# A change to a kernel

A Trainium2 kernel in Tile. Each change is traced through the code before it is run; then its result is given, and at the end why.

## The inputs

From the reference program:

~~~python
D_MODEL = 1024
BATCH = 1
SEQ = 512
DEPTH = 2
GRID_W = 64
CTX_LEN = 256
EPS = 1e-6
CONV_DIM = 512
CONV_WIDTH = 31
MLSTM_HEADS = 4
MLSTM_QK = 64
MLSTM_V = 128
MLSTM_CHUNK = 64
AB_SIZES = (CONV_DIM, CONV_DIM, MLSTM_HEADS * MLSTM_QK, MLSTM_HEADS * MLSTM_QK,
            MLSTM_HEADS * MLSTM_V, MLSTM_HEADS * MLSTM_V, 4 * MLSTM_HEADS)
AB_IN = sum(AB_SIZES)
AB_OUT = CONV_DIM + MLSTM_HEADS * MLSTM_V
MLA_HEADS = 16
MLA_Q_LORA = 512
MLA_KV_LORA = 256
MLA_NOPE = 64
MLA_ROPE = 32
MLA_V = 64
MLA_QK = MLA_NOPE + MLA_ROPE
MLA_IN = MLA_Q_LORA + MLA_KV_LORA + MLA_ROPE
ROPE_BASE = 10000.0
ATTN_BLOCK = 128
FFN_DIM = 2816
FFN_CONV_WIDTH = 3
DA_HEADS = 4
DA_HEAD_DIM = 64
DA_V_DIM = 2 * DA_HEAD_DIM
DA_QK = 2 * DA_HEADS * DA_HEAD_DIM
DA_WIDTH = DA_HEADS * DA_V_DIM
DIL_GROUPS = ((128, 1), (512, 4), (2048, 16))
DB_HEADS = 8
DB_HEAD_DIM = 64
DB_WIDTH = DB_HEADS * DB_HEAD_DIM
N_BRANCH = 2
FFN_HIDDEN = -(-8 * D_MODEL // (3 * 256)) * 256
Q_BLOCK = 128
def setup_inputs(seed=0):
    out = dict(first_inputs(seed))
    for name, value in second_inputs(seed + 1).items():
        if name != "x":
            out[name + "_2"] = value
    return out
def setup_inputs(seed=0):
    import zlib
    import numpy as np
    out = dict(_drawn_inputs(seed))
    spreads = {}
    factors = {'ab_ln_b': 4.162,
     'mla_q_norm': 8.0,
     'mla_q_gain': 8.0,
     'mla_k_gain': 8.0,
     'ffn_conv_b': 4.343}
    for name, (base, spread) in spreads.items():
        noise = np.random.default_rng([zlib.crc32(name.encode()), seed]).standard_normal(out[name].shape)
        drawn = base * np.exp(spread * noise) if base else spread * noise
        out[name] = jnp.asarray(drawn.astype(out[name].dtype))
    for name, factor in factors.items():
        out[name] = (out[name] * factor).astype(out[name].dtype)
    return out
~~~

## The kernel

This version passes the check below. Parts that the changes do not touch are left out, as marked.

~~~python
import math
from contextlib import ExitStack, contextmanager
from itertools import chain
import numpy as np
import concourse.bass as bass
import concourse.tile as tile
import concourse.bacc as bacc
from concourse import mybir
from concourse.bass_utils import run_bass_kernel_spmd
F32 = mybir.dt.float32
F32R = mybir.dt.float32r
AF = mybir.ActivationFunctionType
# ... lines 13 to 15 left out
P = 128
# ... lines 17 to 201 left out
class Prog:
    def __init__(self, tc, I, dbg=None):
        self.tc, self.nc, self.I = tc, tc.nc, I
        self.dbg = dbg
        self.pins = []
        self.pinned = False
        self.marks = []
        self.cnt = self.cols = self.owed = 0
# ... lines 210 to 215 left out
    def dump(self, name, aps):
        if self.dbg is None or name not in self.dbg:
            return
        for i, ap in enumerate(aps):
# ... lines 220 to 226 left out
    def ps(self, tag="mm"):
        self.cnt += 1
        return self.psp.tile([P, 512], F32, name=f"ps_{tag}_{self.cnt}", tag=tag)
# ... lines 230 to 234 left out
        self.nc.sync.dma_start(t[:, :n], src)
        return t
    def weights(self, src, n=WC, lo=None):
        r = self.raw(src, n)
        h = self.tl(self.wp, [P, WC], "whi", F32R)
        l = self.tl(self.wp, [P, WC], "wlo", F32R)
        self.nc.scalar.copy(h[:, :n], r[:, :n])
        (lo or self.nc.vector).tensor_tensor(l[:, :n], r[:, :n], h[:, :n].bitcast(F32), ALU.subtract)
        return h, l
    def split(self, *a, **k):
        self.split_g(*a, **k)()
    def split_g(self, hi, lo, src, scale=None, bias=None):
        nc = self.nc
        if bias is not None:
            nc.scalar.activation(hi, src, AF.Identity, bias=bias)
            return lambda: nc.vector.scalar_tensor_tensor(lo, src, bias, hi.bitcast(F32), ALU.add, ALU.subtract)
        if scale is not None:
            nc.scalar.activation(hi, src, AF.Copy, scale=scale)
            return lambda: nc.vector.scalar_tensor_tensor(lo, src, scale, hi.bitcast(F32), ALU.mult, ALU.subtract)
        nc.scalar.copy(hi, src)
        return lambda: nc.vector.tensor_tensor(lo, src, hi.bitcast(F32), ALU.subtract)
    def pin(self, ins):
        if self.pinned:
            self.tc.keep_in_program_order(ins)
        return ins
    def by_parts(self, parts, units, cost, make, factor, loop):
        left, each = iter(()), 0
        self.pinned = True
        for a, b in parts:
            t, at = 0, self.LOOP
            for u in units:
                t += cost(a, b) / 2400
                while at + each / 2 < t + 0.4 and next(left, 0) != 0:
                    at += each
                make(u, a, b)
                at = max(at, t + 0.4) + each / 3
            next(left, None)
            R = factor(a, b)
            for _ in left:
                pass
            left, each = loop(R, a, b), (b - a) * 1.13 / 256
        for _ in left:
            pass
        self.pinned = False
    LOOP = 4.0
    def mm3(self, out, a, b, first, last):
        mm = self.nc.tensor.matmul
        mm(out, a[0], b[0], start=first, stop=False)
        mm(out, a[0], b[1], start=False, stop=False)
        mm(out, a[1], b[0], start=False, stop=last)
    def pe(self, ins):
        self.last_pe = ins
# ... lines 287 to 295 stand in the diff
            self.run_t += x.shape[-1]
            if len(self.pins) > 1 and self.run_t >= self.pins[1][0]:
                self.pins.pop(0)
            t, ins = self.pins[0]
            if t + 12000 < self.run_t and not self.marks:
                self.pins = []
            elif t <= self.run_t:
                with self.tc.issue_after(ins.ins):
                    return self.nc.tensor.matmul(out, w, x, **k)
        return self.nc.tensor.matmul(out, w, x, **k)
    def fm_g(self, wts, rhs, segs, m=P, tag="mm", every=0):
        mm = self.mm
        outs = [self.ps(tag) for _ in segs]
        n = len(wts)
        for k, (wh, wl, c) in enumerate(wts):
            xh, xl = rhs[k]
            for (w, x, f, s) in (
                (wh, xh, k == 0, False), (wh, xl, False, False), (wl, xh, False, k == n - 1)
            ):
                for o, (lo, hi) in zip(outs, segs):
                    mm(o[:m, : hi - lo], w[:, c : c + m], x[:, lo:hi], start=f, stop=s)
            if every and (k + 1) % every == 0 and k + 1 < n:
                yield
        return outs
    def fmk_g(self, src, rhs, segs, tag="mm", every=0):
        wh, wl = self.weights(src)
        return (yield from self.fm_g([(wh, wl, P * k) for k in range(KD)], rhs, segs, P, tag, every))
    @staticmethod
    def whole(g):
        while True:
            try:
                next(g)
            except StopIteration as e:
                return e.value
    def fm(self, *a, **k):
        return self.whole(self.fm_g(*a, **k))
    def fmk(self, *a, **k):
        return self.whole(self.fmk_g(*a, **k))
    def tm(self, lhss, wts, n, tags=("mm",) * 2 + ("ml",) * 3 + ("st",)):
        mm = self.mm
        outs = [self.ps(t) for _, t in zip(lhss, tags)]
        for k, (wh, wl, c) in enumerate(wts):
            ws = slice(c, c + n)
            for o, lhs in zip(outs, lhss):
                ah, al = lhs[k]
                mm(o[:, :n], ah, wh[:, ws], start=(k == 0), stop=False)
                mm(o[:, :n], ah, wl[:, ws], start=False, stop=False)
                mm(o[:, :n], al, wh[:, ws], start=False, stop=(k == len(wts) - 1))
        return outs
    def rstd(self, blocks, dim, eps, name, more=None):
        nc = self.nc
        n = len(blocks)
        st = self.ps("st")
        for i, b in enumerate(blocks):
# ... lines 350 to 365 left out
    def over(self, cols, out, mat="I"):
        for i, c in enumerate(cols):
# ... lines 368 to 385 left out
    def factor(self, S, a, b):
        cols = [(i * P, i * P + P) for i in range((b - a) // P)]
        r = self.rstd([S[0][:, a + i : a + j] for i, j in cols], D, EPS, "x2", [S[1][:, i:j] for i, j in cols])
        one = self.last_mm
        R = self.ps("st")
        self.over([r[:, i : i + 1] for i in range(len(cols))], R)
        self.pins, self.run_t = [(self.PIN[0], one), (self.PIN[1], self.last_mm)], 0
# ... lines 393 to 407 left out
        ps = self.ps("ad")
# ... lines 409 to 429 left out
        ps = self.ps("ad")
# ... lines 431 to 456 left out
    def fill(self, us):
        self.owed += 2400 * us
        while self.owed > 0:
            if not self.step():
                self.owed = 0
    WAIT = 1
    def step(self):
        c = self.cols
        if next(self.side_work, 0) in (0, self.WAIT):
            return False
        self.owed -= self.cols - c
# ... lines 468 to 473 left out
    def first(self):
# ... lines 475 to 477 left out
        with tc.tile_pool(name="n0", bufs=2) as tp, tc.tile_pool(name="raw0", bufs=self.RAW0) as rp:
# ... lines 479 to 489 left out
            R = [self.ps("st") for _ in range(2)]
# ... lines 491 to 518 left out
        return hs, [[lat[i], c] for i, c in enumerate((ctx[0][:, :TC], ctx[1][:, :TC], ctx[0][:, TC:]))]
# ... lines 520 to 566 left out
    def mixer0(self, hs, made):
        nc, tc, I = self.nc, self.tc, self.I
        SEG = self.SEG
        with tc.tile_pool(name="m0a", bufs=1) as mp, tc.tile_pool(name="m0t", bufs=2) as tp:
            def pair():
# ... lines 572 to 583 left out
            def work():
# ... lines 585 to 587 left out
                for j in range(4):
                    if j == self.NORM:
                        yield from self.conv_norm(mp, accs, mixc)
                    t = pair()
# ... lines 592 to 600 left out
            for i in range(4):
                t = pair()
# ... lines 603 to 613 left out
            for tb, o in enumerate(os):
# ... lines 615 to 662 left out
    def conv_g(self, mp, j, hs, cw, made=None):
# ... lines 664 to 684 left out
        for c, w in enumerate(order):
# ... lines 686 to 703 left out
    def conv_norm(self, mp, accs, mix):
# ... lines 705 to 713 left out
        def both(cols):
            l, c = self.ps("st"), self.ps("st")
            self.over([cols[:, 2 + i : 3 + i] for i in range(4)], l)
            self.over([cols[:, i : i + 1] for i in range(2)], c)
            return l, c
        st = self.ps("st")
        for i, o in enumerate(offs):
# ... lines 721 to 757 left out
    def gates0(self, mp, tp, G16):
        nc = self.nc
        pt = self.ps("st")
        for tb in range(6):
            nc.tensor.transpose(pt[:, 16 * tb : 16 * tb + 16], G16[:, tb * P : tb * P + P], self.con("I")[:16, :16])
        gt = mp.tile([P, 6, 2, 2, 4], F32, name="gt")
        nc.scalar.copy(gt.rearrange("p t d x h -> p (t d x h)"), pt[:, :96])
# ... lines 765 to 788 left out
                o = self.ps("st")
# ... lines 790 to 806 left out
        for xi, src in enumerate((LI, LF, F_)):
            o = self.ps("st")
# ... lines 809 to 811 left out
        o = self.ps("st")
# ... lines 813 to 828 left out
    def mlstm(self, tp, q, k_, v1, gate, th):
# ... lines 830 to 834 left out
                l, c = self.ps("st"), self.ps("st")
# ... lines 836 to 845 left out
        for h in range(4):
# ... lines 847 to 850 left out
            for ib in range(6):
# ... lines 852 to 893 left out
                for d, (s, js) in enumerate(S):
# ... lines 895 to 908 left out
            def end(h=h, hs=hs, ss=ss):
                rs = self.rstd_of(ss, 6, 128, EPS, "l6")
                nc.vector.tensor_tensor(hs, hs, rs.unsqueeze(2).to_broadcast([P, 6, P]), ALU.mult)
                while len(th) <= h:
                    self.more(1)
                for (a, b), t in zip(self.SEG, th[h]):
                    pt = self.ps("st")
                    for i in range((b - a) // P):
                        nc.tensor.transpose(pt[:, i * P : i * P + P], hs[:, a // P + i, :], self.con("I"))
                    nc.vector.scalar_tensor_tensor(t, t, 1.0, pt[:, : b - a], ALU.add, ALU.mult)
        end()
    def conv_ffn(self, layer, hs, ctx, begin, sq, loop=None):
# ... lines 921 to 925 left out
        with tc.tile_pool(name=f"f{layer}", bufs=1) as fp:
# ... lines 927 to 933 left out
            for pi, kt in enumerate(PARTS):
# ... lines 935 to 992 left out
    def ffn_down(self, layer, hid, w, m2, segs, lo, after=None):
# ... lines 994 to 1008 left out
    def mixer1a(self, mp, hs):
        nc, tc, I = self.nc, self.tc, self.I
        SEG = self.SEG
        if True:
# ... lines 1013 to 1016 left out
            with tc.tile_pool(name="m1t", bufs=2) as tp, self.psums(5, 3):
                acc = self.tl(tp, [P, TA], "sqa")
                for k, os in enumerate(self.staged([I["m_ckv"][k] for k in range(2)], hs, True)):
# ... lines 1020 to 1029 left out
                pt = self.ps("st")
                for tb in range(6):
                    nc.tensor.transpose(pt[:, 32 * tb : 32 * tb + 32], kr[:, tb * P : tb * P + P], self.con("I")[:32, :32])
                k0 = self.tl(tp, [P, 6, 32], "k0")
                nc.scalar.copy(k0.rearrange("p t c -> p (t c)"), pt[:, :192])
# ... lines 1035 to 1038 left out
                for n in ("q", "k"):
                    tb_ = mp.tile([P, 4, 4, 16], F32, name=f"rt_{n}")
                    g = self.par(f"{n}_rope")
                    for i, (cs, lo) in enumerate((("mcos", 0), ("msin", 16), ("msin", 0), ("mcos", 16))):
# ... lines 1043 to 1053 left out
                    nc.vector.tensor_tensor(KR[:, 2:6, o : o + 16], KR[:, 2:6, o : o + 16], t1, op)
                acc = self.tl(tp, [P, TA], "sqa")
                for k in range(4):
                    (o,) = self.fmk(I["m_cq"][k], hs, SEG[:1])
                    self.split(cq[k][0], cq[k][1], o, scale=self.par("q_norm", k, k + 1))
                    if k == 0:
                        nc.scalar.activation(acc[:, :T], o, AF.Square)
                    else:
                        s = self.tl(tp, [P, TA], "sqt")
                        nc.scalar.activation(s[:, :T], o, AF.Square)
                        nc.gpsimd.tensor_tensor(acc[:, :T], acc[:, :T], s[:, :T], ALU.add)
                rq = self.rstd([acc[:, i * P : i * P + P] for i in range(4)], 512, EPS, "rq")
            self.lat = (cq, ckv, KR, krs, rc, rq, tabs)
    def mixer1b(self, m1, h2):
        nc, tc, I = self.nc, self.tc, self.I
        cq, ckv, KR, krs, rc, rq, tabs = self.lat
        if True:
            with tc.tile_pool(name="m1b", bufs=2) as tp, self.psums(2, 2, 2):
                new = [([], [], [], []) for _ in range(4)]
                turned = [([], []) for _ in range(4)]
                heads = [[] for _ in range(4)]
                nxt = []
                def make(qd):
                    q = self.mla_q(tp, qd, cq, rq, tabs["q"], *new[qd][2:])
                    kv = self.mla_kv(tp, qd, ckv, rc, KR, krs, *new[qd][:2])
                    if qd:
                        yield from q
                        yield from kv
                    else:
                        for n in (2, 1, 1, 1, 1):
                            for _ in range(n):
                                next(kv)
                            next(q, None)
                        nxt.append(make(1))
                        for _ in range(self.EARLY):
                            next(nxt[0])
                    yield from turn(qd, 0)
                def turn(qd, i):
                    return self.mla_turn(tp, new[qd][0], new[qd][2], 2 * i, turned[qd][i])
                def out(qd):
                    for mg in range(2):
                        w = self.weights(I["m_o"][mg * 4 + qd])
                        for di in range(4):
                            d = 4 * mg + di
                            (o,) = self.fm([(w[0], w[1], 512 * k + P * di) for k in range(2)], heads[qd], [(0, T)])
                            xs = self.xs(d, TC, TA)
                            nc.vector.scalar_tensor_tensor(xs, o, self.m(1, 2, d, 0), xs, ALU.mult, ALU.add)
                            yield
                def work():
                    for qd in range(4):
                        while self.at < qd:
                            yield self.WAIT
# ... lines 1106 to 1111 stand in the diff
                    for qd in range(4):
                        self.at = qd
                        for i in range(2):
                            self.until(lambda: len(turned[qd][i]) == 2)
                            if (qd, i) == (3, 0):
                                m1.close()
                                self.hp = h2.enter_context(tc.tile_pool(name="h2", bufs=16, side="right"))
# ... lines 1119 to 1132 stand in the diff
                ws = [self.weights(I["m_o"][mg * 4 + 3]) for mg in range(2)]
                st = self.turn(
                    1, 3, self.h_tiles(T), self.tl(tp, [P, TA], "p", bufs=4)[:, :T],
                    lambda: self.tl(tp, [P, 6, 256], "pT", bufs=3)[:, 0],
                )
                def unit(d, a, b):
                    w = ws[d // 4]
                    (o,) = self.fm([(w[0], w[1], 512 * k + P * (d % 4)) for k in range(2)], ohl, [(a - TC, b - TC)])
                    xs = self.xs(d, a, b)
                    self.pin(nc.vector.scalar_tensor_tensor(xs, o[:, : b - a], self.m(1, 2, d, 0), xs, ALU.mult, ALU.add))
                    self.turn_sq(st, d, a, b)
                self.by_parts(
                    [(TC + a, TC + b) for a, b in self.HALF], range(KD), lambda a, b: 6 * (b - a), unit,
                    lambda a, b: self.turn_factor(st, a, b), lambda R, a, b: self.turn_loop(st, R, a, b),
                )
                return st[2]
    EARLY = 3
    def mla_kv(self, tp, qd, ckv, rc, KR, krs, Ks, Vs):
        nc = self.nc
        w = self.weights(self.I["m_ukv"][qd])
        for tb in range(6):
            sl = slice(tb * P, tb * P + P)
            (o,) = self.tm([[(c[0][:, sl], c[1][:, sl]) for c in ckv]], [(w[0], w[1], 512 * k) for k in range(2)], 512)
            v = self.tl(tp, [P, 256], "V", bufs=12)
            nc.scalar.activation(v, o[:, 256:512], AF.Copy, scale=rc[:, tb : tb + 1])
            k = self.tl(tp, [P, 4, 96], "K", bufs=11)
            nc.vector.tensor_scalar_mul(
                k[:, :, 0:64], o[:, 0:256].rearrange("p (h c) -> p h c", h=4), rc[:, tb : tb + 1]
            )
            sq = self.tl(tp, [P, 4, 96], "qsq")
            nc.scalar.activation(sq[:, :, 0:64], k[:, :, 0:64], AF.Square)
            ss = self.small([P, 4], "kss")
            nc.vector.tensor_reduce(ss, sq[:, :, 0:64], AX.X, ALU.add)
            nc.vector.tensor_scalar(ss, ss, krs[:, tb : tb + 1], 1.0, ALU.add, ALU.mult)
            rk = self.rstd_of(ss, 4, 96, EPS, "k4")
            nc.gpsimd.tensor_tensor(k[:, :, 0:64], k[:, :, 0:64], rk.unsqueeze(2).to_broadcast([P, 4, 64]), ALU.mult)
            nc.gpsimd.tensor_tensor(
                k[:, :, 64:96], KR[:, tb].unsqueeze(1).to_broadcast([P, 4, 32]),
                rk.unsqueeze(2).to_broadcast([P, 4, 32]), ALU.mult,
            )
            Ks.append(k)
            Vs.append(v)
            yield
    def mla_q(self, tp, qd, cq, rq, tab, Qs, scs):
        nc = self.nc
        ws = [self.weights(self.I["m_uq"][qd * 2 + i], 768) for i in range(2)]
        for tb in range(4):
            sl = slice(tb * P, tb * P + P)
            (o,) = self.tm(
                [[(c[0][:, sl], c[1][:, sl]) for c in cq]],
                [(ws[k // 2][0], ws[k // 2][1], 384 * (k % 2)) for k in range(4)], 384,
            )
            q = self.tl(tp, [P, 4, 96], "Q", bufs=8)
            nc.scalar.activation(q.rearrange("p h c -> p (h c)"), o[:, :384], AF.Copy, scale=rq[:, tb : tb + 1])
            sq = self.tl(tp, [P, 4, 96], "qsq")
            nc.scalar.activation(sq, q, AF.Square)
            ss = self.small([P, 4], "kss")
            nc.vector.tensor_reduce(ss, sq, AX.X, ALU.add)
            r = self.rstd_of(ss, 4, 96, EPS, "k4")
            sc = self.tl(self.sm, [P, 2, 4], "qsc", bufs=8)
            nc.vector.tensor_scalar_mul(sc[:, 0], r, 96.0 ** -0.5)
            nc.vector.tensor_scalar_mul(sc[:, 1], r, -(96.0 ** -0.5))
            t = self.tl(tp, [P, 4, 4, 16], "rot", bufs=1)
            r1, r2 = q[:, :, 64:80], q[:, :, 80:96]
            for i, src in enumerate((r1, r2, r1, r2)):
                nc.gpsimd.tensor_tensor(t[:, i], src, tab[:, i, tb].unsqueeze(1).to_broadcast([P, 4, 16]), ALU.mult)
            nc.vector.tensor_tensor(r1, t[:, 0], t[:, 1], ALU.subtract)
            nc.vector.tensor_tensor(r2, t[:, 2], t[:, 3], ALU.add)
            Qs.append(q)
            scs.append(sc)
            yield
    def mla_turn(self, tp, K, Q, h0, out):
        nc = self.nc
        ident = self.con("I")
        for h in (h0, h0 + 1):
            kt = self.tl(tp, [96, TA], "kT", bufs=4)
            for a, n in ((0, 4), (4, 2)):
                pt = self.ps("st")
                for i in range(n):
                    nc.tensor.transpose(pt[:96, i * P : i * P + P], K[a + i][:, h, :], ident)
                dst, src = kt[:, a * P : (a + n) * P], pt[:96, : n * P]
                if a == 0:
# ... lines 1215 to 1229 stand in the diff
        kT, qT = turned
        h = 2 * pair + i
        qb = 2 * g + qi
        s = self.psp.two()
        for c in range(2):
            pe(nc.tensor.matmul(
                s[:, c, :384], qT[:, qb * P : qb * P + P], kT[:, c * 384 : c * 384 + 384], start=True, stop=True
            ))
        mx = self.small([P, 1], "mx")
        nc.vector.tensor_reduce(mx, s[:, :, :384], AX.XY, ALU.max)
        nb = self.small([P, 1], "nb")
        nc.vector.tensor_tensor(nb, mx, qs[qb][:, 1, h : h + 1], ALU.mult)
        p = self.tl(tp, [P, TA], "p", bufs=4)
        sm = self.small([P, 1], "sm")
        nc.scalar.activation(
            p.rearrange("p (c n) -> p c n", c=2), s[:, :, :384], AF.Exp, bias=nb, scale=qs[qb][:, 0, h : h + 1],
            accum_out=sm,
        )
        rs = self.small([P, 1], "rsm")
        nc.vector.reciprocal(rs, sm)
        nc.vector.tensor_scalar_mul(p, p, rs)
        yield
        if qi == 0:
            if i == 0:
# ... lines 1254 to 1261 stand in the diff
            src = pt[:, : n * P].rearrange("p (k q) -> p k q", k=n)
            if (a == 0) == (qi == 0):
                nc.vector.tensor_copy(dst, src)
            else:
                nc.scalar.copy(dst, src)
        yield
        if (i, qi) != (1, 1):
            return
        if g == 0:
            out.append([self.tl(tp, [P, T], "mo", F32R, bufs=8) for _ in range(2)])
        o = self.ps()[:, :256]
        for kb in range(6):
            for c in range(2):
                pe(nc.tensor.matmul(
                    o[64 * c : 64 * c + 64], V[kb][:, 128 * pair + 64 * c : 128 * pair + 64 * c + 64],
                    pTs[c][:, kb, :], start=(kb == 0), stop=(kb == 5),
# ... lines 1278 to 1283 stand in the diff
        return g, xg, tile2, sq
    def pre_x(self, st, k, a, b):
        self.pre_part(st, k, a - TC, b - TC)
    def pre_part(self, st, k, a, b):
        low = self.pre_g(st, k, a, b)
        self.pin(low())
    def pre_g(self, st, k, a, b):
        nc = self.nc
        g, xg, acc, sq = st
        x = self.xl[k][:, a:b]
        low = self.split_g(xg[k][0][:, a:b], xg[k][1][:, a:b], x, scale=self.par(g, k, k + 1))
        if k == 0:
            nc.scalar.activation(acc[:, a:b], x, AF.Square)
        else:
            s = sq()
            nc.scalar.activation(s[:, : b - a], x, AF.Square)
            self.pin(nc.gpsimd.tensor_tensor(acc[:, a:b], acc[:, a:b], s[:, : b - a], ALU.add))
        return low
    def post_loop(self, ys, R, g, a, b, after):
        nc = self.nc
        low = None
        after_last = int(g == "ffn_post1")
        for k in range(KD):
            y, x = ys[k][:, a:b], self.xl[k][:, a:b]
            self.pin(nc.vector.scalar_tensor_tensor(y, y, self.par(g, k, k + 1), R[:, : b - a], ALU.mult, ALU.mult))
            self.pin((nc.gpsimd if k in self.XP[after_last] else nc.vector).tensor_tensor(x, x, y, ALU.add))
            before, low = low, after(k, a, b)
            if before:
                self.pin(before())
            yield
        if low:
            self.pin(low())
    XP = ((), (0, 2, 4, 6))
    def make_R(self, acc):
        r = self.rstd([acc[:, i * P : i * P + P] for i in range(4)], D, EPS, "x4")
        Rp = self.ps("st")
        self.over([r[:, i : i + 1] for i in range(4)], Rp)
        R = self.tl(self.xgp, [P, T], "R", bufs=1)
        self.nc.scalar.copy(R, Rp)
        return R
    def rope(self, ap, ps):
        nc = self.nc
        out = self.tl(ap, [P, T], "qk", bufs=self.QK)
        nc.scalar.copy(out, ps)
        sw = self.tl(ap, [P, T], "rsw", bufs=3)
        for a in (0, 64):
            nc.scalar.dma_start(sw[a : a + 32], out[a + 32 : a + 64])
            nc.scalar.dma_start(sw[a + 32 : a + 64], out[a : a + 32])
        nc.vector.tensor_tensor(out, out, self.CR, ALU.mult)
        nc.gpsimd.tensor_tensor(sw, sw, self.SR, ALU.mult)
        nc.vector.tensor_tensor(out, out, sw, ALU.add)
        return out
    QK = 11
    def mixer2(self, l, xg, acc, after):
# ... lines 1338 to 1347 left out
        with tc.tile_pool(name=f"ma{l}", bufs=2) as ap:
# ... lines 1349 to 1376 left out
                return gt
            def gates(d):
                for i in range(2):
                    yield from project(I[f"d_gt{l}"][2 * d + i], gts[d], gate)
            def stack(h):
                self.until(lambda: len(dq[h]) == 2)
                return self.stack(ap, four(h % 2, F32R), *dq[h])
            srcs = [I[f"d_qk{l}"][i] for i in range(8)]
            qk = {}
            for i, (o,) in enumerate(self.staged(srcs[:3], xg)):
                dq[i // 2].append(rope(o))
            def work():
                yield from project(srcs[3], dq[1], rope)
                yield from self.values(ap, l, 0, xg, nat, r, 0, va)
                for i in range(4, 8):
                    yield from project(srcs[i], dq[i // 2], rope)
                yield from self.values(ap, l, 1, xg, win, r, 8, vw)
                yield from self.values(ap, l, 2, xg, cls, r, 4, v1)
                for i in range(24):
                    if i == 8:
                        yield from self.values(ap, l, 3, xg, cls, r, 4, v2)
                    yield from project(I[f"l_qk{l}"][i], lq[i // 6], rope)
                for d in range(3):
                    yield from gates(d)
            def units():
                for h in range(4):
                    for qb in range(4):
                        if (h, qb) == (3, 3):
                            self.until(lambda: len(lq[0]) == 6)
                        yield 1, self.FILL[0], self.diff_unit(ap, h, qb, qk[h], va, lam, of[h], sub)
                        if (h, qb) == (0, 1):
                            qk[1] = stack(1)
                        if qb == 3 and h < 2:
                            qk[h + 2] = stack(h + 2)
                        elif qb == 3:
                            t = four(h % 2)
                            if h == 2:
                                nc.sync.dma_start(t, I["dmask"])
                                qk["dm"] = t
                            else:
                                of.extend(t[:, i] for i in range(4))
                for hp in range(4):
                    pT = []
                    for u in range(8):
                        if u == self.READY:
                            self.until(lambda: hp == 3 or len(lq[hp + 1]) == 6)
                        yield 2, self.FILL[1 + (hp > 0)], self.dil_unit(
                            ap, hp, u // 4, u % 4, lq[hp], (vw, v1, v2), qk["dm"], of[4 + hp], pT
                        )
            self.side_work = work()
            self.owed = 0
# ... lines 1428 to 1434 stand in the diff
            S = [self.tl(ap, [P, T], "rsw", bufs=3), None]
            def made(o, d, a, b):
                self.add_sq(S, d, o, a, lambda: self.tl(ap, [P, T], "p", bufs=4))
                nc.scalar.copy(ys[d][:, a:b], o)
            for d in range(5):
                (o,) = self.fmk(I[f"d_wo{l}"][d], mg, [(0, T)])
                made(o, d, 0, T)
            ws = [self.weights(I[f"d_wo{l}"][d]) for d in range(5, KD)]
            st = self.pre(
                f"ffn_pre{l}", self.tl(ap, [P, T], "rsw", bufs=3), lambda: self.tl(ap, [P, T], "p", bufs=4)
            )
            def unit(d, a, b):
                w = ws[d - 5]
                (o,) = self.fm([(w[0], w[1], P * k) for k in range(KD)], mg, [(a, b)])
                made(o[:, : b - a], d, a, b)
            self.by_parts(
                self.HALF, range(5, KD), lambda a, b: 24 * (b - a), unit, lambda a, b: self.factor(S, a, b),
                lambda R, a, b: self.post_loop(ys, R, f"mix_post{l}", a, b, lambda *q: self.pre_g(st, *q)),
            )
            return after(*st[1:3])
    def until(self, cond):
        while not cond():
            self.step()
    def merge(self, ap, l, gates, gts, of):
        nc, I = self.nc, self.I
        o2 = []
        for k in range(8):
            tags = ("v", 12) if k < 6 else ("qk", self.QK)
            hl = [self.tl(ap, [P, T], tags[0], F32R, bufs=tags[1]) for _ in range(2)]
            self.split(hl[0], hl[1], of[k])
            o2.append(hl)
        lows = [self.tl(ap, [P, 4, T], "pT", F32R) for _ in range(2)]
        rest = self.tl(ap, [P, 4, T], "of", F32R, bufs=1)
        mg = []
        for d in range(KD):
            wh, wl = self.weights(I[f"d_wab{l}"][d])
            g = gts[d]
            for i in range(2):
                (q,) = self.fm([(wh, wl, P * k) for k in range(4 * i, 4 * i + 4)], o2[4 * i : 4 * i + 4], [(0, T)])
                nc.vector.scalar_tensor_tensor(g[i], g[i], 1.0, q, ALU.add, ALU.mult)
            nc.gpsimd.tensor_tensor(g[0], g[0], g[1], ALU.add)
            hl = [self.tl(ap, [P, T], "od", F32R, bufs=4) if d < 4 else rest[:, d - 4], lows[d // 4][:, d % 4]]
            self.split(hl[0], hl[1], g[0], scale=0.5)
            mg.append(hl)
            if d + 3 < KD:
                self.whole(gates(d + 3))
        return mg
    def lam(self, ap, l):
        nc = self.nc
        p = self.tl(ap, [P, 2, 2, 64], "p", bufs=4)
        nc.sync.dma_start(p.rearrange("p a b c -> p (a b c)"), self.I["lam"][l])
# ... lines 1486 to 1488 left out
        nc.vector.tensor_reduce(s, t, AX.X, ALU.add)
        nc.scalar.activation(s, s, AF.Exp)
        out = self.small([P, 1], "lam")
        init = 0.8 - 0.6 * math.exp(-0.3 * l)
        nc.vector.tensor_tensor(out, s[:, 1:2], s[:, 0:1], ALU.subtract)
        nc.vector.tensor_scalar_add(out, out, -init)
        return out
    def values(self, ap, l, vi, xg, blocks, r, r0, out):
        nc = self.nc
        mm = self.mm
        outs = [self.ps() for _ in blocks]
        for c in range(4):
            wh, wl = self.weights(self.I[f"d_v{l}"][4 * vi + c])
            for kk in range(2):
                k = 2 * c + kk
                ws = slice(512 * kk, 512 * kk + 512)
                for o, block in zip(outs, blocks):
                    xh, xl = block(xg[k][0]), block(xg[k][1])
                    mm(o, xh, wh[:, ws], start=(k == 0), stop=False)
                    mm(o, xh, wl[:, ws], start=False, stop=False)
                    mm(o, xl, wh[:, ws], start=False, stop=(k == KD - 1))
                if k < KD - 1:
                    yield
        for i, o in enumerate(outs):
            v = self.tl(ap, [P, T], "v", bufs=12)
            if i % 2:
                nc.scalar.activation(v, o, AF.Copy, scale=r[:, r0 + i : r0 + i + 1])
            else:
                nc.vector.tensor_scalar_mul(v, o, r[:, r0 + i : r0 + i + 1])
            out.append(v)
        yield
    def stack(self, ap, t, q, k):
        nc = self.nc
        halves = (slice(0, 64), slice(64, 128))
        def swapped(src):
            sw = self.tl(ap, [P, T], "rsw", bufs=3)
            for c, r in enumerate(halves):
                self.SWQ(sw[halves[1 - c]], src[r])
            return sw
        qt, kt = t[:, :2], t[:, 2:]
        kl = self.tl(ap, [P, T], "qk", F32R, bufs=self.QK)
        for src, to in ((k, kt), (q, qt)):
            sw = swapped(src)
            for c, r in enumerate(halves):
                nc.scalar.copy(to[r, c], src[r])
                o = halves[1 - c]
                if src is k:
                    nc.gpsimd.tensor_copy(to[o, c], sw[o])
                    nc.vector.tensor_tensor(kl[r], k[r], to[r, c].bitcast(F32), ALU.subtract)
                else:
                    nc.scalar.copy(to[o, c], sw[o])
                    nc.vector.tensor_tensor(to[o, c], sw[o], to[o, c].bitcast(F32), ALU.subtract)
# ... lines 1541 to 1548 stand in the diff
        def retire(fill):
            nonlocal late
# ... lines 1551 to 1556 stand in the diff
            late = u
# ... lines 1558 to 1564 stand in the diff
            self.fill(fill[0])
            if len(now) > ahead:
                retire(fill)
        while now:
            retire(fill)
        next(late, 0)
        self.marks, self.pins = [], []
    def diff_unit(self, ap, h, qb, qk, va, lam, of, sub):
        nc, pe = self.nc, self.pe
        mm, ident = nc.tensor.matmul, self.con("I")
        q, k, kl = qk
        sl = slice(qb * P, qb * P + P)
        sm = self.small([P, 2], "dsm")
        ps_, s_ = [], []
        for c in range(2):
            s = self.ps("st")
            s_.append(s)
            r = slice(64 * c, 64 * c + 64)
            pe(mm(s, q[:, c, sl], k[:, c], start=True, stop=False))
            pe(mm(s, q[r, c, sl], kl[r], start=False, stop=True))
            mx = self.small([P, 1], "mx")
            nc.vector.tensor_reduce(mx, s, AX.X, ALU.max)
            nc.vector.tensor_scalar_mul(mx, mx, -0.125)
            p = self.tl(ap, [P, T], "p", bufs=4)
            nc.scalar.activation(p, s, AF.Exp, bias=mx, scale=0.125, accum_out=sm[:, c : c + 1])
            ps_.append(p)
            if c == 0:
                yield
        rs = self.small([P, 2], "drs")
        nc.vector.reciprocal(rs, sm)
        nc.vector.tensor_tensor(rs[:, 1:2], rs[:, 1:2], lam, ALU.mult)
        nc.vector.tensor_scalar_mul(ps_[1], ps_[1], rs[:, 1:2])
        nc.vector.scalar_tensor_tensor(ps_[0], ps_[0], rs[:, 0:1], ps_[1], ALU.mult, ALU.add)
        yield
        if qb == 0:
            self.aT = self.tl(ap, [P, 4, 4, P], "pT")
            self.ss = self.small([P, 4], "dss")
        aT, ss = self.aT, self.ss
        for kb in range(4):
            pe(nc.tensor.transpose(s_[0][:, kb * P : kb * P + P], ps_[0][:, kb * P : kb * P + P], ident))
        nc.scalar.copy(aT[:, qb].rearrange("p k q -> p (k q)"), s_[0])
        yield
        self.until(lambda: len(va) == 4)
        o = s_[1][:, :P]
        for kb in range(4):
            pe(mm(o, aT[:, qb, kb], va[kb][:, h * P : h * P + P], start=(kb == 0), stop=(kb == 3)))
        nc.scalar.copy(of[:, sl], o)
        nc.scalar.activation(ps_[0][:, :P], o, AF.Square, accum_out=ss[:, qb : qb + 1])
        self.spare = s_[0]
        if qb < 3:
            return
        r = self.rstd_of(ss, 4, P, 1e-5, "d4")
# ... lines 1617 to 1619 left out
        pt = self.spare if h < 3 else self.ps("st")
        for i in range(4):
            pe(nc.tensor.transpose(pt[:, i * P : i * P + P], ov[:, i], ident))
        nc.scalar.activation(of, pt, AF.Copy, scale=sub)
    def dil_unit(self, ap, hp, c, b, t, vs, dm, of, pTs):
# ... lines 1625 to 1628 left out
        s = self.ps("st")
# ... lines 1630 to 1657 left out
        o = self.ps("st")
# ... lines 1659 to 1662 left out
        for w in range(4):
            for half in range(2):
                for c, h in enumerate(hs):
# ... lines 1666 to 1669 left out
        for b in range(4):
            for g in (1, 2):
                for c, h in enumerate(hs):
# ... lines 1673 to 1677 left out
    def ffn2(self, l, xg, acc, nxt, after):
        nc, tc, I = self.nc, self.tc, self.I
        R = self.make_R(acc)
        with tc.tile_pool(name=f"sf{l}", bufs=1) as fp, tc.tile_pool(name=f"st{l}", bufs=2) as tp:
# ... lines 1682 to 1717 left out
            for pi, kt in enumerate(PARTS):
# ... lines 1719 to 1737 left out
    def psums(self, mm, st, two=0, **more):
        return Psums(self, dict(mm=mm, st=st, two=two, **more))
    def run(self, out, stop=None):
# ... lines 1741 to 1743 left out
        with (
            tc.tile_pool(name="cons", bufs=1) as cp,
            tc.tile_pool(name="small", bufs=4) as self.sm,
            tc.tile_pool(name="w", bufs=3) as self.wp,
        ):
# ... lines 1749 to 1760 left out
            with tc.tile_pool(name="xl", bufs=8) as self.xlp, ExitStack() as late:
                if not self.block1():
                    return
                self.xgp = late.enter_context(tc.tile_pool(name="xg", bufs=16))
# ... lines 1765 to 1789 left out
    def block1(self):
# ... lines 1791 to 1793 left out
        with (
            tc.tile_pool(name="xc", bufs=8) as self.xcp, tc.tile_pool(name="ad", bufs=1) as self.adp,
            tc.tile_pool(name="h1", bufs=16) as self.hp,
# ... lines 1797 to 1828 left out
        self.before = getattr(self.prog, "psp", None)
# ... lines 1830 to 1850 left out
~~~

## The check

Each version is built for the chip and then run in the instruction-level simulator with its race detector on. The run must end, and the outputs must be finite and agree with the reference within bounds. A version can fail by a data race, a semaphore race, a deadlock, NaN or inf, wrong values, a read of memory that it has not written, or a refusal by the build. The simulator fills memory that was never written with NaN and refuses most reads of bytes that still belong to an earlier tile. Tile gives a tile its slot at its first write; tiles of one tag take their slots in the order in which the code first writes them, while other ready work may be reordered; a deadlock over slots is found when the kernel is built.

## Change 1, to the kernel above

~~~diff
--- before.py
+++ after.py
@@ -287,9 +287,9 @@
         return ins
     def mark(self):
         self.marks.append(self.last_pe)
-        self.pins = [(0, self.marks[-self.LAG])] if len(self.marks) >= self.LAG else []
+        self.pins = [(0, self.marks[-self.lag])] if len(self.marks) >= self.lag else []
         self.run_t = 0
-    LAG = 6
+    LAG = (8, 8)
     def mm(self, out, w, x, **k):
         self.cols += x.shape[-1]
         if self.pins:
@@ -1106,6 +1106,8 @@
                         yield from turn(qd, 1)
                         if qd < 3:
                             yield from make(qd + 1) if qd else nxt[0]
+                        while self.done < qd:
+                            yield self.WAIT
                         if qd:
                             yield from out(qd - 1)
                 def units():
@@ -1119,14 +1121,14 @@
                             for g in range(2):
                                 for h in range(2):
                                     for qi in range(2):
-                                        yield 1, self.FILLM[qd], self.mla_unit(
+                                        yield self.AHEAD, self.FILLM[qd], self.mla_unit(
                                             tp, new[qd][1], new[qd][3], i, g, h, qi, turned[qd][i][h], heads[qd]
                                         )
                 for _ in make(0):
                     pass
                 self.side_work = work()
-                self.owed = 0
-                self.attend(units())
+                self.owed = self.at = self.done = 0
+                self.attend(units(), self.LAG[0])
                 while self.step():
                     pass
                 ohl = heads[3]
@@ -1215,15 +1217,18 @@
                     nc.scalar.activation(dst, src, AF.Copy, scale=self.par("k_gain", rows=96))
                 else:
                     nc.vector.tensor_scalar_mul(dst, src, self.par("k_gain", rows=96))
+                self.cols += 2 * n * P
+                yield
             qt = self.tl(tp, [96, T], "qT", bufs=4)
             pt = self.ps("st")
             for i in range(4):
                 nc.tensor.transpose(pt[:96, i * P : i * P + P], Q[i][:, h, :], ident)
             nc.scalar.activation(qt, pt[:96], AF.Copy, scale=self.par("q_gain", rows=96))
             out.append((kt, qt))
-            self.cols += 20 * P
+            self.cols += 8 * P
             yield
-    FILLM = ((0.8, 0.7, 0.5),) * 4
+    AHEAD = 1
+    FILLM = ((0.6, 0.5, 0.3, 0, 0.6),) * 4
     def mla_unit(self, tp, V, qs, pair, g, i, qi, turned, out):
         nc, pe = self.nc, self.pe
         ident = self.con("I")
@@ -1254,8 +1259,10 @@
                 self.pTs = []
             self.pTs.append(self.tl(tp, [P, 6, 256], "pT", bufs=3))
         pTs = self.pTs
-        for b, (a, n) in enumerate(((0, 4), (4, 2))):
-            pt = s[:, b]
+        for a, n in ((0, 4), (4, 2)):
+            if a:
+                yield
+            pt = self.ps("st")
             for j in range(n):
                 pe(nc.tensor.transpose(pt[:, j * P : j * P + P], p[:, (a + j) * P : (a + j + 1) * P], ident))
             dst = pTs[i][:, a : a + n, qi * P : qi * P + P]
@@ -1278,6 +1285,7 @@
                 ))
         qs_ = slice(g * 256, g * 256 + 256)
         self.split(out[pair][0][:, qs_], out[pair][1][:, qs_], o)
+        self.done += pair & g
     HALF = ((0, 256), (256, 512))
     def pre(self, g, tile2, sq):
         xg = [[self.tl(self.xgp, [P, TX], "xg", F32R) for _ in range(2)] for _ in range(KD)]
@@ -1428,7 +1436,7 @@
             self.fill(self.FILL[3][0])
             qk[0] = stack(0)
             self.fill(self.FILL[3][1])
-            self.attend(units())
+            self.attend(units(), self.LAG[1])
             self.side(999)
             mg = self.merge(ap, l, gates, gts, of)
             ys = [self.tl(ap, [P, T], "v", bufs=12) for _ in range(KD)]
@@ -1541,8 +1549,8 @@
         return qt, kt, kl
     FILL = ((1.2, 3.7, 1.2, 1.2), (3.5, 2.2, 1.2), (2, 1.2, 0.7), (4, 12))
     READY = 5
-    def attend(self, units):
-        now, late = [], None
+    def attend(self, units, lag):
+        now, late, self.lag = [], None, lag
         def stage(u):
             next(u, 0)
             self.mark()
@@ -1551,6 +1559,9 @@
             u = now.pop(0)
             stage(u)
             self.fill(fill[1])
+            for f in fill[4:]:
+                stage(u)
+                self.fill(f)
             stage(u)
             if late:
                 stage(late)
@@ -1558,7 +1569,7 @@
             self.fill(fill[2])
         for ahead, fill, u in units:
             stage(u)
-            if len(fill) > 3:
+            if len(fill) == 4:
                 self.fill(fill[3])
                 stage(u)
             now.append(u)
~~~

### Trace

1. The hunks, in order.
- `mark` reads `self.lag`; `LAG` becomes the tuple `(8, 8)`.
- `work()` gains `while self.done < qd: yield self.WAIT` before `out(qd - 1)`.
- `units()` yields `self.AHEAD`; `self.owed = self.at = self.done = 0`; `attend` gets a lag.
- `mla_turn` yields after each K chunk and splits its `self.cols` charge; it touches tags `kT`, `qT`, `st`.
- `FILLM` becomes 5 numbers.
- `mla_unit` transposes into two `self.ps("st")` tiles with a yield between them, instead of `s[:, b]`.
- `self.done += pair & g` ends the PV stage.
- `attend` sets `self.lag`, runs extra stages for `fill[4:]`, and tests `len(fill) == 4`.

2. New names. `self.lag` is written on the first line of `attend`, and the only printed callers of `mark` are inside `attend`. Both printed `attend` calls pass a lag. `self.done` is zeroed before `attend`, and `make(0)`, which runs earlier, never reads it. `b` disappears from the transpose loop; the printed code that follows uses only `a` and `n`. Left-out lines might use `LAG`; none can be seen. The names resolve.

3. Stage counts. `mla_unit` now stops after the softmax, after chunk (0,4), and after chunk (4,2); then it runs PV or returns. In `attend`, `stage(u)` runs the softmax. In `retire`, the first `stage(u)` does chunk one, the loop over `fill[4:] = (0.6,)` does chunk two, and the next `stage(u)` does PV. The later `stage(late)` meets an exhausted generator, and `next(u, 0)` tolerates that. `FILLM` has length 5, so the early branch is skipped. For `diff_unit`, `FILL[0]` has length 4, so the early branch still runs and `fill[4:]` is empty. `FILL[1]` and `FILL[2]` have length 3, as before. No stage is lost.

4. Does `self.pTs` change under a suspended unit? `retire` completes chunk one, chunk two and PV of one unit before it pops the next, and stage 1 does not touch `self.pTs`. The local `pTs = self.pTs` is taken in chunk one. At (i,qi)=(1,1) both tiles hold columns 0:256 of every kb, written by qi=0 and qi=1. With 3 `pT` slots, the next g's i=0 takes the spare slot, and its i=1 takes a slot whose PV was emitted earlier. This closes.

5. PSUM shapes and lifetimes. `self.psums(2, 2, 2)` gives 2 `mm`, 2 `st` and 2 `two` slots, and a `two` tile spans 2 banks, which makes 8 banks; no count changed. `ps` returns [P, 512] F32, and 4 transposes fill exactly 512 columns. The Trainium skill's PSUM page bounds one output to one 2 KiB bank, which 512 fp32 fill. `s` is now last read by the Exp, so it is held for less time. Copies out of `pt` run on VectorE or ScalarE, both allowed to read PSUM.

6. Can the shared `st` tag deadlock? `mla_turn` uses `st` too, with a new yield inside a head. Each `pt` there is allocated, filled and evacuated before the `yield`. The unit does likewise. So no `st` tile stays open across a yield. An evacuation could still block if its destination slot were freed only by code emitted later; that means `kT`, `qT` and `pT`. `pT` closed in step 4, which leaves `kT` and `qT` with 4 slots each.

7. `kT` by numbers. Pair n has two heads, and pair n+2 reuses pair n's slots. The tight case is turn 2 (inside `nxt[0]`), which runs while pair 0's units are still being issued. Work before it: turn 1 costs 2 × 20 × 128 = 5120 columns. Then comes one remaining `mla_q` block, since `EARLY = 3`, at 4·3·384 = 4608. Then 6 `mla_kv` blocks at 2·3·512 = 3072, or 18432. Turn 2 starts at 28160. The head charge is 1024 + 512 + 1024 = 2560, still 20·P.

8. Fill available before unit k+1's first stage is 0.6(k+1) + 1.4k µs at 2400 columns per µs. At k=5 it is 10.6 µs = 25440; at k=6 it is 12.6 µs = 30240. So turn 2 head 0 begins after unit 6's scores, and head 0's last reader is unit 5 (g=1, h=0, qi=1). Head 1 begins at 30720, which is above 30240, so unit 7, its last reader, has been emitted. The old fill, 0.8·7 + 1.2·6 = 12.8 µs, was exactly 30720; the new one has more margin. Finer yields do not move the start of head 1.

9. Later pairs. Turn 3 waits for `self.at >= 1`, which is set after all of pair 1's score stages. Turn 4 follows 5120 + 4·4608 + 18432 = 41984 columns, about 8.7 units at 4800 per unit, after pair 2's 8 units. qd=2 repeats this. Every reused slot has its readers emitted first.

10. Can the new WAIT loop hang `until`? `until` spins on `step` with no units advancing, so a pending WAIT would be fatal. Pair (1,0) needs turn 2, in the qd=0 iteration, where `done < 0` is false. Pair (1,1) needs turn 3, before the qd=1 wait. Pair (2,0) needs `make(2)`, also before that wait. Pair (2,1) needs turn 5, past `done < 1`; the last unit of qd=0 was retired when the second unit of qd=1 was staged, so done is 1. Pair (3,0) needs `make(3)`, before `done < 2`. Pair (3,1) needs done ≥ 2, long reached. The closing `while self.step()` comes after `attend` has retired everything, with done = 4. `pair & g` is 1 once per qd, at pair 1, g 1. No spin is possible.

11. `mo` slots: 8 tiles, 4 per qd, so `heads[2]` reuses those of `heads[0]`, read by `out(0)`. From `at = 1` the work is 5120 + 36864 + 5120 + 8·3072 = 71680 columns, about 14.9 units of the 16 in qd=1. `out(0)` is therefore emitted before qd=2's first PV. The per-unit total is 2.0 µs both before and after. `done` reaches 1 around the second unit, well before `out(0)` is reached near unit 10, so no fill is thrown away.

12. `V` (12 slots): `make(2)`'s first V follows 5120 + 18432 columns, after qd=0's last PV. The weights tag has 3 slots, and none is held across the new WAIT. Pools at (3,0): `m1.close()` comes after `turned[3][0]`, hence after `make(3)`.

13. The larger lag. `issue_after` adds an edge from a matmul to `marks[-8]`, an instruction emitted earlier. Such edges follow program order; the longer lag only loosens them. With slots granted in tag order and all readers emitted earlier, program order stays a feasible schedule.

14. Weighing. The riskiest new access is the unit's `pt = self.ps("st")` against `mla_turn`'s `st` tiles. It closes because each `pt` is evacuated before its `yield` and the `kT` readers precede the reuse (30240 < 30720). Values are unchanged: same transposes, same copies. The forecast is that it passes.

Verdict before the run: it passes the check (chance of passing: 87 in 100).

### Result

The version passed the check.

## Why change 1 passed

A near version read memory that it had not written, or went out of bounds:

~~~text
RuntimeError: Attempt to read data for sbuf tensor mo_2238_11963 (id: 1641) accessed memory that's potentially conflicting with
  - mo_1718_10232 (line 232, 
~~~

From that version to this one (the hunks that bear on the fault; 7 others are left out):

~~~diff
--- before.py
+++ after.py
@@ -1107,4 +1107,6 @@
                         if qd < 3:
                             yield from make(qd + 1) if qd else nxt[0]
+                        while self.done < qd:
+                            yield self.WAIT
                         if qd:
                             yield from out(qd - 1)
@@ -1126,6 +1128,6 @@
                     pass
                 self.side_work = work()
-                self.owed = 0
-                self.attend(units())
+                self.owed = self.at = self.done = 0
+                self.attend(units(), self.LAG[0])
                 while self.step():
                     pass
@@ -1222,8 +1226,8 @@
             nc.scalar.activation(qt, pt[:96], AF.Copy, scale=self.par("q_gain", rows=96))
             out.append((kt, qt))
-            self.cols += 20 * P
+            self.cols += 8 * P
             yield
-    AHEAD = 2
-    FILLM = ((0.8, 0.7, 0.5),) * 4
+    AHEAD = 1
+    FILLM = ((0.6, 0.5, 0.3, 0, 0.6),) * 4
     def mla_unit(self, tp, V, qs, pair, g, i, qi, turned, out):
         nc, pe = self.nc, self.pe
@@ -1280,4 +1286,5 @@
         qs_ = slice(g * 256, g * 256 + 256)
         self.split(out[pair][0][:, qs_], out[pair][1][:, qs_], o)
+        self.done += pair & g
     HALF = ((0, 256), (256, 512))
     def pre(self, g, tile2, sq):
~~~

The sharpest risk is `out(qd - 1)` reading `heads[qd - 1]` before its last PV is emitted. At qd=3 no `make` precedes `out(2)`, only `turn(3, 1)`: 5120 columns. The columns g=1 of the pair 1 `mo` tiles are written only by unit 15 of qd=2.

In the near version, `AHEAD = 2` lets two units of qd=3 be staged before that PV. The fills until then are 0.8+0.7+0.5+0.8+0.7 = 3.5 µs, 8400 columns, so `out(2)` starts first. Its matmul reads a `mo` half not yet written in a slot last held by an older `mo` tile, as the message shows; likely heads[2] over heads[0].

Here `while self.done < qd: yield self.WAIT` holds `out(qd - 1)` until `self.done += pair & g` has counted that PV. `AHEAD = 1` also brings the PV forward: 0.6+0.5+0.6 = 1.7 µs, 4080 columns, below 5120. The kernel before the change had no wait, but `yield 1` gave 0.8+0.7 = 1.5 µs, 3600 columns.

The deciding rule comes from the code and the message: a read emitted before its write has nothing to wait for. This version without the wait: not run.

On a chip. No chip run of this version is shown, and a pass in the simulator leaves that open.

The trace in hindsight. The forecast was right. Steps 3, 10 and 11 carried it: the stage counts, the wait that cannot spin, and the `mo` reuse. Step 10 is false in "retired when the second unit of qd=1 was staged": with `AHEAD` 1, unit 15 is retired right after the first unit of qd=1 is staged; its conclusion stands. Step 11 tested only `out(0)`, which `make(2)` puts at 47104 columns, 9.8 units in. It left `out(2)`, the tight case at 5120 columns, without a test of read before write. The pass settles the doubts on a deadlock over `kT` reuse and shared `st` slots, which is found when the kernel is built. No step named a fault.

To carry over. When a software pipeline's depth or fill changes, find the iteration with the least work ahead of a consumer (here qd=3, with no `make`) and check that the producer's last write is emitted before the consumer's read, by a counter or by recounted columns.
